# A change to a kernel

A Trainium2 kernel in raw Bass. Each change is traced through the code before it is run; then its result is given, and at the end why.

## The inputs

From the reference program:

~~~python
D_MODEL = 1024
BATCH = 1
SEQ = 256
DEPTH = 1
N_MEM = 256
EPS = 1e-6
S5_WIDTH = D_MODEL // 2
S5_GROUP = 16
S5_GROUPS = S5_WIDTH // S5_GROUP
S5_STATE = 64
DT_MIN = 1e-3
DT_MAX = 1e-1
M_WIDTH = D_MODEL // 2
M_HEADS = 4
M_HEAD_DIM = M_WIDTH // M_HEADS
M_CONV = 4
M_CHUNK = 128
X_HEADS = 4
X_HEAD_DIM = D_MODEL // X_HEADS
D_FF = ((8 * D_MODEL // 3 + 255) // 256) * 256
FFN_CONV = 3
IN_WIDTHS = (S5_WIDTH, M_WIDTH, M_WIDTH, M_WIDTH, M_WIDTH, M_HEADS, M_HEADS, 2 * D_MODEL)
IN_WIDTH = sum(IN_WIDTHS)
DEPTH_2 = 2
Q_BLOCK = 128
LN_EPS = 1e-5
RMS_EPS = 1e-5
N_BUCKETS = 32
MAX_DISTANCE = 2048
N_BIAS_COLS = 16
A_HEADS = 4
A_QK = 64
A_V = 128
B_PAIRS = ((128, 1), (512, 4), (2048, 16))
B_HEADS = 4
B_DIM = 64
C_HEADS = 8
C_KV_GROUPS = 2
C_DIM = 64
CMP_LEN = 32
CMP_STRIDE = 16
CMP_HIDDEN = 256
SLC_BLOCK = 64
SLC_TOP_N = 16
SLC_Q_CHUNK = 32
WIN_SIZE = 512
D_HEADS = 8
D_Q_LORA = 384
D_KV_LORA = 256
D_NOPE = 64
D_ROPE = 32
D_V = 64
ROPE_THETA = 10000.0
CONV_W = 3
def setup_inputs(seed=0):
    out = dict(first_inputs(seed))
    for name, value in second_inputs(seed + 1).items():
        if name != "x":
            out[name + "_2"] = value
    return out
def setup_inputs(seed=0):
    import zlib
    import numpy as np
    out = dict(_drawn_inputs(seed))
    spreads = {}
    factors = {'s5_lam_re': 64.0,
     's5_lam_im': 41.72,
     's5_b_re': 60.504,
     's5_b_im': 59.528,
     's5_c_re': 58.384,
     's5_c_im': 59.496,
     's5_log_dt': 43.184,
     's5_b_glu': 8.0,
     'm_conv_b': 8.0,
     'm_b_i': 8.0,
     'm_norm_g': 4.997,
     'b_gate': 8.0,
     'x_norm_g': 8.0,
     'mem_norm_g': 8.0,
     'f_norm_g': 3.629,
     'f_conv_b': 7.372,
     'ev_lambda_2': 3.395,
     'ev_subln_2': 8.0,
     'od_cmp_pe_2': 8.0,
     'od_q_norm_2': 8.0,
     'od_kv_norm_2': 8.0,
     'ffn_conv_b_2': 8.0}
    for name, (base, spread) in spreads.items():
        noise = np.random.default_rng([zlib.crc32(name.encode()), seed]).standard_normal(out[name].shape)
        drawn = base * np.exp(spread * noise) if base else spread * noise
        out[name] = jnp.asarray(drawn.astype(out[name].dtype))
    for name, factor in factors.items():
        out[name] = (out[name] * factor).astype(out[name].dtype)
    return out
~~~

## The kernel

This version passes the check below. Parts that the changes do not touch are left out, as marked.

~~~python
import math
from contextlib import ExitStack
import concourse.bass as bass
from concourse import mybir
F32 = mybir.dt.float32
F32R = mybir.dt.float32r
BF16 = mybir.dt.bfloat16
I32 = mybir.dt.int32
ACT = mybir.ActivationFunctionType
ALU = mybir.AluOpType
AX = mybir.AxisListType
P = 128
SEQ, D, NT, KD = 256, 1024, 2, 8
H4, DH = 4, 128
S5N = 16
FF = 2816
FT = FF // P
FI = FT // 2
RING = 6
RAW = 3
SLOT = 2048
NEG = -1.0e30
RMS_EPS_1, RMS_EPS_2, LN_EPS = 1e-6, 1e-5, 1e-5
ALPHA = 4.0 ** 0.25
# ... lines 25 to 30 stand in the diff
C_ID, C_FLIP, C_TRI, C_ONE, C_MASK, C_HALF, C_ROPE, C_END = 0, 128, 256, 384, 512, 640, 642, 706
VECS = [
    [("mix_norm_g", 8), ("x_norm_g", 8), ("mem_norm_g", 8), ("f_norm_g", 8), ("m_conv_w", 32), ("m_conv_b", 8),
     ("s5_b_glu", 4), ("s5_d", 4), ("m_norm_g", 4), ("b_gate", 16), ("ev_subln_2", 1), ("od_q_norm_2", 3),
     ("od_kv_norm_2", 2)],
    [("s5_lam_re", 16), ("s5_lam_im", 16), ("od_cmp_pe_2", 32), ("f_conv_b", 44)],
    [("f_conv_w01", 88)],
    [("f_conv_w2", 44), ("ffn_conv_b_2", 44)],
    [("ffn_conv_w_20", 66)],
    [("ffn_conv_w_21", 66)],
    [("ln_g_2", 32), ("ln_b_2", 32)],
]
VROWS = [sum(n for _, n in vs) for vs in VECS]
class Sem:
    def __init__(self, h):
        self.h, self.made, self.seen = h, 0, {}
    def inc(self, n=1):
        self.made += n
        return self.h, n
    def last(self):
        return self.h, self.made
    def at(self, n):
        return self.h, n
    def next(self, who, n=1):
        self.seen[who] = self.seen.get(who, 0) + n
        return self.h, self.seen[who]
def bc(ap, axis, shape):
    return ap.unsqueeze(axis).broadcast_to(shape)
def shaped(a, dims):
    if len(dims) == 1:
        return a
    names = "abcd"[:len(dims)]
    return a.rearrange(f"p ({' '.join(names)}) -> p {' '.join(names)}", **dict(zip(names[1:], dims[1:])))
class Kernel:
    def __init__(self, nc, ins, out):
        self.nc, self.I, self.out = nc, ins, out
        self.T, self.A, self.V, self.G, self.S = nc.tensor, nc.scalar, nc.vector, nc.gpsimd, nc.sync
        self.ctx = ExitStack()
        sem = self.sem
        self.s_act, self.s_dve, self.s_pool = sem("s_act_step"), sem("s_dve_step"), sem("s_pool_step")
        self.s_filled = [sem(f"s_filled{b}") for b in range(8)]
        self.s_drained = [sem(f"s_drained{b}") for b in range(8)]
        self.bank_free, self.fills = [None] * 8, [0] * 8
        self.rot = 0
        self.s_x0, self.s_x1, self.s_cst, self.s_zb = sem("s_x0_in"), sem("s_x1_in"), sem("s_constants_in"), sem("s_zeros_made")
        self.s_mem, self.s_vec, self.s_s5in = sem("s_mem_in"), sem("s_vec_in"), sem("s_s5_in")
        self.s_gb, self.s_lp, self.s_w2 = sem("s_gate_bias_in"), sem("s_lambda_in"), sem("s_w2_in")
        self.s_oh, self.s_brow, self.s_flip = sem("s_onehot_in"), sem("s_bias_row_out"), sem("s_flip_in")
        self.s_rows = [sem(f"s_rows{i}_in") for i in range(2)]
        self.s_ring = [sem(f"s_ring{i}_in") for i in range(RING)]
        self.s_raw = [sem(f"s_raw{i}_in") for i in range(RAW)]
        self.s_out = sem("s_out")
        self.s_whi1, self.s_wlo1 = sem("s_w1_high"), sem("s_w1_low")
        self.s_hi, self.s_lo, self.s_unit = sem("s_w_high"), sem("s_w_low"), sem("s_unit_done")
        self.s_ss, self.s_var, self.s_std, self.s_rstd = sem("s_sumsq"), sem("s_var"), sem("s_std"), sem("s_rstd")
        self.s_xa, self.s_xv, self.s_xn = sem("s_xnorm_act"), sem("s_xnorm_dve"), sem("s_tile_normed")
        self.s_xrow, self.s_ln = sem("s_x_gain_in"), sem("s_x_quarter_normed")
        self.s_hhi = sem("s_h_high")
        self.s_tap, self.s_gelu, self.s_prod, self.s_ghi, self.s_g = sem("s_tap"), sem("s_gelu"), sem("s_product"), sem("s_g_high"), sem("s_gated")
        self.s_max, self.s_tb, self.s_final, self.s_zero = sem("s_row_max"), sem("s_table"), sem("s_final_norm"), sem("s_zeros")
        self.s_lam, self.s_lexp, self.s_subln = sem("s_lambda"), sem("s_lambda_exp"), sem("s_subln")
        self.s_diff, self.s_nsa = sem("s_differential_heads"), sem("s_nsa_heads")
        self.s_xs, self.s_rot, self.s_gates = sem("s_blocks"), sem("s_rotated"), sem("s_gates")
        self.setup_memory()
    def sem(self, name):
        return Sem(self.ctx.enter_context(self.nc.semaphore(name)))
    def sb(self, name, shape, dt=F32):
        return self.ctx.enter_context(self.nc.sbuf_tensor(name, shape, dt))
    def setup_memory(self):
        nc = self.nc
        self.X = self.sb("X", [P, NT, D])[:, :, :]
        self.hT = self.sb("hT", [P, KD, SEQ])[:, :, :]
        self.rowsb = self.sb("rowsb", [P, 2, D])
        self.cst = self.sb("cst", [P, C_END])
        self.vecT = self.sb("vecT", [P, len(VECS), P])
# ... lines 106 to 112 stand in the diff
                self.over1[name] = c.enter_context(nc.sbuf_tensor(f"early_{name}_parts", [P, *dims], F32R))
        self.early = ExitStack()
        self.ring = self.early.enter_context(nc.sbuf_tensor("ring", [P, RING, SLOT], F32))
        self.memT = self.early.enter_context(nc.sbuf_tensor("memT", [P, KD, SEQ], F32))[:, :, :]
        self.ar = self.early.enter_context(nc.sbuf_tensor("arena", [P, 32 * 1024], F32))
        self.arena_cols = 32 * 1024
        self.ps = self.ctx.enter_context(nc.psum_tensor("ps", [P, 8, 512], F32))
        self.ident = self.cst[:, C_ID:C_ID + P]
        self.ones = self.cst[:, C_ONE:C_ONE + P]
        self.smalls = 0
        self.asked = self.sm(1)
    def sm(self, n):
        a = self.small[:, self.smalls:self.smalls + n]
        self.smalls += n
        assert self.smalls <= 1024
        return a
    def place(self, at, *dims):
        n = math.prod(dims)
        assert at + n <= self.arena_cols, (at, n)
        return shaped(self.ar[:, at:at + n], dims)
    def cols(self, name, n):
        for b, vs in enumerate(VECS):
            r = 0
            for m, k in vs:
                if m == name:
                    return self.vecT[:, b, r:r + n]
                r += k
    def col(self, name, i):
        return self.cols(name, i + 1)[:, i:i + 1]
    def a1(self, ins):
        ins.then_inc(*self.s_act.inc())
        self.A.wait_ge(*self.s_act.last())
    def v1(self, ins):
        ins.then_inc(*self.s_dve.inc())
        self.V.wait_ge(*self.s_dve.last())
    def g1(self, ins):
        ins.then_inc(*self.s_pool.inc())
        self.G.wait_ge(*self.s_pool.last())
    def done(self, eng, ins, s):
        ins.then_inc(*s.inc())
        eng.wait_ge(*s.last())
    def take(self, *banks):
        for b in banks:
            if self.bank_free[b] is not None:
                self.T.wait_ge(*self.bank_free[b])
                self.bank_free[b] = None
    def filled(self, mm, b, also=(), by=None):
        by = by or self.s_filled[b]
        mm.then_inc(*by.inc())
        return self.fill(b, by, also)
    def fill(self, b, by, also=()):
        self.fills[b] += 1
        f = (b, self.fills[b], by.last())
        for a in (b, *also):
            self.bank_free[a] = self.drained(f)
        return f
    def full(self, fill):
        return fill[2]
    def drained(self, fill):
        return self.s_drained[fill[0]].at(fill[1])
    def drain(self, eng, ins, fill):
        ins.then_inc(self.s_drained[fill[0]].h, 1)
        eng.wait_ge(*self.drained(fill))
    def next_bank(self, banks=TAIL):
        self.rot = (self.rot + 1) % len(banks)
        return banks[self.rot]
    def act_rms(self, src, dst, scratch, ss, second=None):
        A = self.A
        self.a1(A.activation(scratch, src[:, 0, :], ACT.Square, accum_out=ss[:, 0:1]))
        if second is not None:
            A.wait_ge(*second)
        self.done(A, A.activation(scratch, src[:, 1, :], ACT.Square, accum_out=ss[:, 1:2]), self.s_ss)
        self.act_root(ss)
        if dst is not None:
            A.wait_ge(*self.s_rstd.next("A"))
            self.done(A, A.activation(dst[:, 0, :], src[:, 0, :], ACT.Copy, scale=ss[:, 0:1]), self.s_xa)
    def act_ask(self, func):
        self.a1(self.A.activation(self.asked, self.zb[:, 0:1], func))
    def act_root(self, ss):
        A = self.A
        A.wait_ge(*self.s_var.next("A"))
        self.done(A, A.activation(ss, ss, ACT.Sqrt), self.s_std)
    def dve_rms(self, src, dst, ss, n, eps):
        V = self.V
        V.wait_ge(*self.s_ss.next("V"))
        self.dve_rstd(ss, n, eps)
        self.done(V, V.tensor_scalar(dst[:, 1, :], src[:, 1, :], ss[:, 1:2], None, ALU.mult), self.s_xv)
    def dve_root(self, ss, n, eps):
        self.dve_var(ss, n, eps)
        self.V.wait_ge(*self.s_std.next("V"))
    def dve_var(self, ss, n, eps):
        self.done(self.V, self.V.tensor_scalar(ss, ss, 1.0 / n, eps, ALU.mult, ALU.add), self.s_var)
    def dve_rstd(self, ss, n, eps):
        self.dve_root(ss, n, eps)
        self.done(self.V, self.V.reciprocal(ss, ss), self.s_rstd)
    def pe_wait_normed(self):
        self.T.wait_ge(*self.s_xa.next("T"))
        self.T.wait_ge(*self.s_xv.next("T"))
    def pe_transposes(self, src, kt=KD, banks=TAIL):
        T, out = self.T, []
        for k0 in range(0, kt, 2):
            b = self.next_bank(banks)
            self.take(b)
            for kk in range(min(2, kt - k0)):
                for t in range(NT):
                    mm = T.transpose(self.ps[:, b, (2 * kk + t) * P:(2 * kk + t + 1) * P],
                                     src[:, t, (k0 + kk) * P:(k0 + kk + 1) * P], self.ident)
            out.append(self.filled(mm, b))
        return out
    def act_drain_gain(self, fills, dst, gain, kt=KD):
        A = self.A
        for i, k0 in enumerate(range(0, kt, 2)):
            if k0 % 4 == 0:
                continue
            A.wait_ge(*self.full(fills[i]))
            n = min(2, kt - k0)
            for kk in range(n):
                src = self.ps[:, fills[i][0], kk * SEQ:(kk + 1) * SEQ]
                ins = A.activation(dst[:, k0 + kk, :], src, ACT.Copy, scale=self.col(gain, k0 + kk))
                if kk == n - 1:
                    self.drain(A, ins, fills[i])
                else:
                    self.a1(ins)
    def dve_drain_gain(self, fills, dst, gain, kt=KD):
        V = self.V
        for i, k0 in enumerate(range(0, kt, 2)):
            if k0 % 4:
                continue
            V.wait_ge(*self.full(fills[i]))
            n = min(2, kt - k0)
            for kk in range(n):
                src = self.ps[:, fills[i][0], kk * SEQ:(kk + 1) * SEQ]
                ins = V.tensor_scalar(dst[:, k0 + kk, :], src, self.col(gain, k0 + kk), None, ALU.mult)
                if kk == n - 1:
                    self.drain(V, ins, fills[i])
                else:
                    self.v1(ins)
    def dve_drain_plain(self, fills, dst, kt=KD):
        V = self.V
        for i, k0 in enumerate(range(0, kt, 2)):
            V.wait_ge(*self.full(fills[i]))
            self.drain(V, V.tensor_copy(dst[:, k0:k0 + 2, :], self.ps[:, fills[i][0], :].rearrange("p (a n) -> p a n", a=2)), fills[i])
    def pe_wait_drained(self, fills):
        for f in fills:
            self.T.wait_ge(*self.drained(f))
    def block1_memory(self):
        p = self.place
        self.Tr, self.Ti, self.Ttmp = p(0, S5N, SEQ), p(4096, S5N, SEQ), p(29800, S5N, P)
        self.M, self.Mt = p(15408, 8, SEQ), p(17456, 2, SEQ)
        self.ySr, self.yGr, self.yMr, self.Mr = (self.over1[n][:, :, :, :] for n in ("yS", "yG", "yM", "M"))
        self.W1, self.W1scr = p(8192, NT, D), p(10240, D)
        self.VR, self.LD = p(11264, len(VECS), P), p(12160, P)
        self.qk, self.dg, self.E, self.ST = p(8192, 8, SEQ), p(10240, 8, P), p(11264, 8, P), p(12288, 8, P)
        self.N, self.kw, self.C = p(13312, 8, 132), p(14368, 4, P), p(14880, 4, 132)
        self.Sw, self.h8, self.Tn, self.sq = self.dg, p(25704, 8, P), p(11264, 4, 132), p(12288, 8, P)
        self.W5 = [p(8192 + i * 1024, 4, SEQ) for i in range(7)]
        self.sg, self.yG = p(8192, 4, SEQ), p(9216, 4, SEQ)
        self.uT, self.yS, self.yM = p(15408, 4, SEQ), p(16432, 4, SEQ), p(17456, 4, SEQ)
        self.qkp = p(18480, 8, SEQ + 3)
        self.va, self.o = p(20552, 2, H4, 132), p(21608, 2, 512)
        self.gates, self.memscr = p(22632, 16, SEQ), p(22632, D)
        self.BT = [p(26728 + i * 512, 4, P) for i in range(2)]
        self.Bf = [p(27752 + i * 512, S5N, 32) for i in range(2)]
        self.Cs = self.Bf
        self.Cn, self.Ct = [p(28776 + i * 512, 4, 2, 64) for i in range(2)], p(28776, S5N, 32)
        self.vX = self.hT.rearrange("p k n -> p (k n)").rearrange("p (t d) -> p t d", t=NT)
        self.kX = self.rowsb[:, :, :].rearrange("p a (b c) -> p (a b) c", c=SEQ)
        self.MEM = self.rowsb[:, :, :]
        self.ld2 = self.sm(2)
        sm16 = lambda: self.sm(S5N)
        self.logdt, self.dt, self.ex, self.r = sm16(), sm16(), sm16(), sm16()
        self.gif = self.sm(16).rearrange("p (c n) -> p c n", c=2)
    def early_units(self):
        I = self.I
        w_in, wkv = I["w_in"][0], I["x_wkv"][0]
        hT, mT = self.hT, self.memT
        u = [("F", w_in, 512, hT, KD, 256, 256)]
        u += [("T", w_in, 2560, hT, KD, 8, 8)]
        u += [("F", w_in, 512 + c * 256, hT, KD, 256, 256) for c in range(1, 4)]
        u += [("F", w_in, c * 256, hT, KD, 256, 256) for c in range(2)]
        u += [("T", w_in, 1536 + c * 256, hT, KD, 256, 256) for c in range(2)]
        u += [("T", w_in, 2048 + c * 256, hT, KD, 256, 256) for c in range(2)]
        u += [("F", w_in, 2568 + c * 256, hT, KD, 256, 256) for c in range(8)]
        u += [("F", wkv, c * 256, mT, KD, 256, 256) for c in range(4)]
        values = [("T", wkv, D + c * 256, mT, KD, 256, 256) for c in range(4)]
        u += values[0:3]
        u += [("F", I["s5_w_glu"][0], 0, self.ySr, 4, 512, 256)]
        u += values[3:4]
        u += [("F", I["w_br_s5"][0], c * 512, self.yGr, 4, 512, 256) for c in range(2)]
        u += [("F", I["w_br_m"][0], c * 512, self.yMr, 4, 512, 256) for c in range(2)]
        u += [("T", I["w_out"][0], c * 256, self.Mr, KD, 256, 256) for c in range(4)]
        self.eu = u
        self.eu_fills = [None] * len(u)
        self.split1 = (26, 28, 29, 30, 31, 32, 33, 34, 35)
        self.place1 = dict(zip(self.split1, (0, 1, 2, 0, 1, 2, 0, 1, 3)))
        self.before1 = {29: 26, 30: 26, 31: 28, 32: 29, 33: 30, 34: 31, 35: 31}
    def sync_loads(self):
        S, I = self.S, self.I
        S.dma_start(self.X[:, 0, :], I["x"][0, 0:P]).then_inc(*self.s_x0.inc(16))
        S.dma_start(self.X[:, 1, :], I["x"][0, P:2 * P]).then_inc(*self.s_x1.inc(16))
        S.dma_start(self.cst[:, :], I["cst"]).then_inc(*self.s_cst.inc(16))
        chunk = lambda a: a.rearrange("(m c) -> m c", c=P)
        flat = {
            "m_conv_w": I["m_conv_w"][0].rearrange("j (m c) -> (j m) c", c=P),
            "s5_d": chunk(I["s5_d"][0].rearrange("g h -> (g h)")),
            "od_cmp_pe_2": I["od_cmp_pe_2"][0].rearrange("a (j b) d -> (a j) (b d)", b=2),
            "s5_lam_re": I["s5_lam_re"][0].rearrange("(n g) p -> n (g p)", g=2),
            "s5_lam_im": I["s5_lam_im"][0].rearrange("(n g) p -> n (g p)", g=2),
            "f_conv_w01": I["f_conv_w"][0, 0:2].rearrange("j (m c) -> (j m) c", c=P),
            "f_conv_w2": chunk(I["f_conv_w"][0, 2]),
            "ffn_conv_b_2": I["ffn_conv_b_2"].rearrange("j (m c) -> (j m) c", c=P),
            "ffn_conv_w_20": I["ffn_conv_w_2"][0].rearrange("j (m c) -> (j m) c", c=P),
            "ffn_conv_w_21": I["ffn_conv_w_2"][1].rearrange("j (m c) -> (j m) c", c=P),
            "ln_g_2": I["ln_g_2"].rearrange("l j (m c) -> (l j m) c", c=P),
            "ln_b_2": I["ln_b_2"].rearrange("l j (m c) -> (l j m) c", c=P),
        }
        n = 0
        for b, vs in enumerate(VECS):
            r = 0
            for name, k in vs:
                src = flat[name] if name in flat else chunk(I[name][0])
                eng = S if n % 2 else self.A
                eng.dma_start(self.VR[r:r + k, b, :], src).then_inc(*self.s_vec.inc(16))
                r += k
                n += 1
        S.dma_start(self.ld2[0:S5N, :], I["s5_log_dt"][0].rearrange("(n g) -> n g", g=2)).then_inc(*self.s_vec.inc(16))
        self.sync_ring(0)
        S.wait_ge(*self.s_vec.last())
    def sync_block1(self):
        S, I = self.S, self.I
        for u in range(1, 7):
            self.sync_ring(u)
        S.dma_start(self.MEM, I["mem"][0].rearrange("(t p) d -> p t d", p=P)).then_inc(*self.s_mem.inc(16))
        for u in range(7, len(self.eu)):
            self.sync_ring(u)
    def ring_view(self, u):
        _, _, _, _, k, per, _ = self.eu[u]
        return shaped(self.ring[:, u % RING, 0:k * per], (k, per))
    def sync_ring(self, u):
        kind, w, c0, _, k, per, n = self.eu[u]
# ... lines 353 to 393 left out
    def act_split1(self, u):
# ... lines 395 to 397 left out
        for c in (slice(0, SLOT // 2), slice(SLOT // 2, SLOT)):
            self.done(self.A, self.A.copy(self.parts1(u)[:, 0, c], self.ring[:, u % RING, c]), self.s_whi1)
    def dve_split1(self, u):
        w, V = self.parts1(u), self.V
        for c in (slice(0, SLOT // 2), slice(SLOT // 2, SLOT)):
# ... lines 403 to 607 left out
    def act_block1(self):
# ... lines 609 to 658 left out
        self.act_part1(self.yS, self.ySr, slice(0, 3), "yS")
# ... lines 660 to 662 left out
        self.act_part1(self.yS, self.ySr, slice(3, 4), "yS")
# ... lines 664 to 668 left out
        sg = self.sg
        for hh in range(2):
# ... lines 671 to 674 left out
            self.a1(A.activation(sg[:, m, :], bank[:, 0, :], ACT.Sigmoid, bias=self.col("s5_b_glu", m)))
            self.drain(A, A.activation(sg[:, m + 1, :], bank[:, 1, :], ACT.Sigmoid, bias=self.col("s5_b_glu", m + 1)), f)
        for hh in range(2):
            A.wait_ge(*self.s5sem["glu"].at(hh + 1))
            self.act_part1(self.yG, self.yGr, slice(2 * hh, 2 * hh + 2), "yG")
# ... lines 680 to 731 left out
    def act_s5_gelu(self, c4):
        A = self.A
        A.wait_ge(*self.drained(self.s5y_fills[c4]))
        self.done(A, A.activation(self.yS[:, c4, :], self.yS[:, c4, :], ACT.Gelu_apprx_tanh), self.s5sem["y"])
    def dve_block1(self):
# ... lines 737 to 777 left out
        self.dve_part1(self.yS, self.ySr, slice(0, 3), "yS")
        self.dve_s5_y(3)
        self.dve_split1(26)
        self.dve_part1(self.yS, self.ySr, slice(3, 4), "yS")
        self.dve_part1(self.yM, self.yMr, slice(0, 4), "yM")
        self.dve_split1(28)
        sg = self.sg
        for hh in range(2):
            c = slice(2 * hh, 2 * hh + 2)
            V.wait_ge(*self.drained(self.eu_fills[26][hh]))
            self.done(V, V.tensor_tensor(self.yG[:, c, :], self.yS[:, c, :], sg[:, c, :], ALU.mult), s5["glu"])
        for hh in range(2):
            self.dve_part1(self.yG, self.yGr, slice(2 * hh, 2 * hh + 2), "yG")
# ... lines 791 to 897 left out
    def dve_s5_scan(self, c4):
# ... lines 899 to 915 left out
        for m in range(4):
            rr = self.r[:, 4 * c4 + m:4 * c4 + m + 1].broadcast_to([P, SEQ])
# ... lines 918 to 925 left out
    def dve_s5_y(self, c4):
        v, f = self.V, self.s5y_fills[c4]
        v.wait_ge(*self.full(f))
        self.drain(v, v.scalar_tensor_tensor(self.yS[:, c4, :], self.uT[:, c4, :], self.col("s5_d", c4), self.ps[:, f[0], 0:256],
# ... lines 930 to 966 left out
    def dve_conv_qk(self, i):
# ... lines 968 to 971 left out
        v1(v.tensor_scalar(qk[:, i, :], qkp[:, i, 0:SEQ], self.col("m_conv_w", i), self.col("m_conv_b", i), ALU.mult, ALU.add))
        for j in range(1, 4):
            ins = v.scalar_tensor_tensor(qk[:, i, :], qkp[:, i, j:j + SEQ], self.col("m_conv_w", 8 * j + i), qk[:, i, :],
# ... lines 975 to 1004 left out
        self.done(v, v.tensor_tensor(N[:, 4:8, 0:129], N[:, 4:8, 0:129], T[:, :, 0:129], ALU.add), m["num"])
        den, h8 = self.den, self.h8
        v.wait_ge(*m["absden"].next("V"))
        v1(v.tensor_tensor(den, den, self.em, ALU.max))
        v1(v.reciprocal(den, den))
        v1(v.tensor_tensor(h8, N[:, :, 0:P], bc(den, 2, [P, 8, P]), ALU.mult))
        v.wait_ge(*self.drained(self.eu_fills[9][0]))
        v.wait_ge(*self.drained(self.eu_fills[10][0]))
        v1(v.tensor_tensor(h8, h8, self.o.rearrange("p c (h d) -> p (c h) d", h=4), ALU.mult))
        v1(v.tensor_tensor(self.sq, h8, h8, ALU.mult))
        v1(v.tensor_reduce(self.ss_m, self.sq, AX.X, ALU.add))
        self.dve_root(self.ss_m, DH, RMS_EPS_1)
        v1(v.reciprocal(self.ss_m, self.ss_m))
        self.done(v, v.tensor_tensor(h8, h8, bc(self.ss_m, 2, [P, 8, P]), ALU.mult), m["h"])
    def pool_block1(self):
        G, I = self.G, self.I
        for b in self.Bf:
            self.g1(G.memset(b, 0.0))
        for i, name in enumerate(("s5_b_re", "s5_b_im")):
            v = I[name][0].rearrange("(n g) p h -> g p n h", g=2)
            for g in range(2):
                G.dma_start(self.Bf[i][64 * g:64 * g + 64, :, 16 * g:16 * g + 16], v[g]).then_inc(*self.s_s5in.inc(16))
        for i, name in enumerate(("s5_c_re", "s5_c_im")):
            v = I[name][0].rearrange("(c m) h p -> (m h) c p", c=4)
            for g in range(2):
                G.dma_start(self.Cn[i][:, :, g, :], v).then_inc(*self.s_s5in.inc(16))
        G.dma_start(self.gbias[:, 0:4], I["m_b_i"][0].partition_broadcast(P)).then_inc(*self.s_gb.inc(16))
        G.dma_start(self.gbias[:, 4:8], I["m_b_f"][0].partition_broadcast(P)).then_inc(*self.s_gb.inc(16))
        self.done(G, G.memset(self.qkp[:, :, 0:3], 0.0), self.s_pads)
        self.done(G, G.memset(self.va[:, :, :, 128:129], 1.0), self.s_pads)
        self.pool_s5_tables()
    def pool_s5_tables(self):
        g, g1 = self.G, self.g1
        g.wait_ge(*self.s5sem["w"].next("G"))
        g1(g.memset(self.Tr[:, :, 0:1], 1.0))
        g1(g.memset(self.Ti[:, :, 0:1], 0.0))
        pr, wi, w2 = self.pr, self.wi, self.w2c
        for e in range(8):
            m = 1 << e
            lo, hi, sh = slice(0, m), slice(m, 2 * m), [P, S5N, m]
            Wr, Wi, tm = bc(pr, 2, sh), bc(wi, 2, sh), self.Ttmp[:, :, 0:m]
            g1(g.tensor_tensor(self.Tr[:, :, hi], self.Tr[:, :, lo], Wr, ALU.mult))
            g1(g.tensor_tensor(tm, self.Ti[:, :, lo], Wi, ALU.mult))
            g1(g.tensor_tensor(self.Tr[:, :, hi], self.Tr[:, :, hi], tm, ALU.subtract))
            g1(g.tensor_tensor(self.Ti[:, :, hi], self.Tr[:, :, lo], Wi, ALU.mult))
            g1(g.tensor_tensor(tm, self.Ti[:, :, lo], Wr, ALU.mult))
            ins = g.tensor_tensor(self.Ti[:, :, hi], self.Ti[:, :, hi], tm, ALU.add)
            if e == 7:
                self.done(g, ins, self.s5sem["tab"])
                continue
            g1(ins)
            g1(g.tensor_tensor(w2, pr, wi, ALU.mult))
            g1(g.tensor_tensor(pr, pr, pr, ALU.mult))
            g1(g.tensor_tensor(wi, wi, wi, ALU.mult))
            g1(g.tensor_tensor(pr, pr, wi, ALU.subtract))
            g1(g.tensor_tensor(wi, w2, w2, ALU.add))
    def block1(self):
        sem = self.sem
        self.s5sem = {n: sem(f"s_s5_{n}") for n in ("ld", "w", "tab", "cn", "x", "y", "glu", "merged", "yS_hi", "yS_lo", "yG_hi", "yG_lo", "yM_hi",
                                                     "yM_lo", "M_hi", "M_lo")}
        self.mls = {n: sem(f"s_mlstm_{n}") for n in ("g", "lse", "lf", "dg", "e", "eexp", "wst", "wexp", "conv", "silu", "num", "absden", "h")}
        self.s_pads = sem("s_pads")
        self.block1_memory()
        self.early_units()
        self.ss_x, self.ss_mem, self.ss_m = self.sm(NT), self.sm(NT), self.sm(8)
        self.wi, self.pr, self.w2c, self.cr, self.ci = (self.sm(S5N) for _ in range(5))
        self.gbias = self.sm(8)
        self.g16 = self.sm(16).rearrange("p (c n) -> p c n", c=2)
        self.ig, self.fx = self.g16[:, :, 0:4], self.g16[:, :, 4:8]
        self.lse, self.lf = (self.sm(8).rearrange("p (c n) -> p c n", c=2) for _ in range(2))
        self.bcum, self.gtot, self.a8 = self.sm(8), self.sm(8), self.sm(8)
        self.amax, self.rm, self.mp = self.sm(4), self.sm(8), self.sm(8)
        self.iw, self.em, self.wst, self.den = self.sm(8), self.sm(8), self.sm(4), self.sm(8)
        self.sync_loads()
        self.pe_block1()
        self.sync_block1()
        self.act_block1()
        self.dve_block1()
        self.pool_block1()
    def late_memory(self):
# ... lines 1085 to 1092 stand in the diff
            with ExitStack() as c:
                c.enter_context(self.nc.sbuf_tensor(f"below{at}", [P, at], F32))
                self.over[at] = c.enter_context(self.nc.sbuf_tensor(f"parts{at}", [P, 2, SLOT], F32R))
        self.ar = self.sb("arena_late", [P, self.arena_cols])
        self.hparts = (self.hTr[:, 0], self.hTr[:, 1])
        self.att_at, self.bt_at = 0, self.arena_cols - NCLS * 256
    def late_units(self):
        I = self.I
        self.lu = lu = []
        def unit(w, c0, k=KD, per=256, split=True):
            lu.append(((k, per), lambda v: [(v, w.rearrange("(k p) n -> p k n", p=P)[:, :, c0:c0 + per])], 1, split))
            return len(lu) - 1
        def ffn(w_up, w_down, first, then=()):
            up, down = w_up.rearrange("(k p) n -> p k n", p=P), w_down.rearrange("(k p) n -> p k n", p=P)
            at, then = {}, list(then)
            def add(n, i):
                if n == "d":
                    lu.append(((2, D), lambda v: [(v, down[:, 2 * i:2 * i + 2, :])], 1, True))
                else:
                    c0 = 256 * (i + FI * (first if n == "a" else 1 - first))
                    lu.append(((KD, 256), lambda v: [(v, up[:, :, c0:c0 + 256])], 1, True))
                at[n, i] = len(lu) - 1
            for i in range(2):
                add("a", i)
                add("b", i)
            for i in range(2, FI - 1):
                add("d", i - 2)
                add("a", i)
                if i in (4, 6, 8) and then:
                    then.pop(0)()
                add("b", i)
            for n, i in (("a", FI - 1), ("d", FI - 1), ("b", FI - 1), ("d", FI - 3), ("d", FI - 2)):
                add(n, i)
            return at
        def way_out(w, k=KD):
            at = {c: unit(w, c * 256, k) for c in WAY_OUT}
            return [at[c] for c in range(4)]
        wk = I["od_w_in_2"][0].rearrange("(k p) n -> p k n", p=P)
        self.u_wq = [unit(I["x_wq"][0], c * 256) for c in range(4)]
        self.u_wo = way_out(I["x_wo"][0])
        self.ev_order = [4, 5, 8, 0, 1, 2, 3, 6, 7, *range(9, 15)]
        at = {}
        def ev(c):
            at[c] = unit(I["ev_w_in_2"][0], c * 256)
        self.u_ffn = [ffn(I["f_w_up"][0], I["f_w_down"][0], 0, [lambda c=c: ev(c) for c in self.ev_order[0:3]])]
        for c in self.ev_order[3:]:
            ev(c)
        self.u_ev = [at[c] for c in range(15)]
        self.u_evo = way_out(I["ev_w_out_2"][0], 6)
        self.u_od = []
        def od(c, n):
            self.u_od.append(unit(I["od_w_in_2"][0], 1280 + c, per=n))
        self.u_ffn.append(ffn(I["ffn_w_up_2"][0], I["ffn_w_down_2"][0], 1,
                              [lambda c=c, n=n: od(c, n) for c, n in ((0, 256), (256, 256), (512, 184))]))
        self.u_kv = []
        for kv in range(2):
            lu.append(((KD, 256), lambda v, kv=kv: [
                (v[:, :, 64 * j:64 * j + 64], wk[:, :, 512 + 128 * kv + 64 * (j // 2):576 + 128 * kv + 64 * (j // 2)])
                for j in range(4)], 4, True))
            self.u_kv.append(len(lu) - 1)
        self.u_q, self.u_k, self.u_uq, self.u_cmp = [], [], [], []
        def queries(i):
            lu.append(((KD, 2, 2, 64), lambda v: [
                (v[:, :, m, g, :], wk[:, :, g * 256 + (2 * i + m) * 64:g * 256 + (2 * i + m) * 64 + 64])
                for m in range(2) for g in range(2)], 4, True))
            self.u_q.append(len(lu) - 1)
        def keys(i):
            lu.append(((KD, 256), lambda v, c0=768 + 128 * i: [
                (v[:, :, 128 * b:128 * b + 128], wk[:, :, c0 + 256 * b:c0 + 128 + 256 * b]) for b in range(2)], 2, True))
            self.u_k.append(len(lu) - 1)
        def compress(i):
            kv, half = divmod(i, 2)
            w1 = I["od_cmp_w1_2"][0, kv].rearrange("(j p) n -> p j n", p=P)
            lu.append(((8, 256), lambda v: [(v, w1[:, 8 * half:8 * half + 8, :])], 1, False))
            self.u_cmp.append(len(lu) - 1)
        queries(0)
        self.u_uq.append(unit(I["od_w_uq_2"][0], 0, 3, 512, False))
        queries(1)
        compress(0)
        keys(0)
# ... lines 1173 to 1180 left out
        at = {c: unit(I["od_w_out_2"][0], c * 256) for c in WAY_OUT[1:]}
# ... lines 1182 to 1196 left out
        self.aside, self.before = {}, {}
# ... lines 1198 to 1223 left out
    def raw_view(self, u):
        dims = self.lu[u][0]
        return shaped(self.raw[:, u % RAW, 0:math.prod(dims)], dims)
# ... lines 1227 to 1231 left out
        S = self.S
# ... lines 1233 to 1265 left out
    def pe_parts(self, u):
        s, dims = self.split_no[u], self.lu[u][0]
        self.T.wait_ge(*self.s_lo.at(2 * s + 2))
        return tuple(shaped(a, dims) for a in self.parts_of(u))
# ... lines 1270 to 1275 left out
    def pe_late(self, u, kind, xT, ready=None, between=None, bank=None):
        T = self.T
        dims, _, _, split = self.lu[u]
        if split:
            wh, wl = self.pe_parts(u)
            if len(dims) == 4:
# ... lines 1282 to 1287 left out
        k = dims[0]
        halves, fills = max(1, math.prod(dims[1:]) // 256), []
# ... lines 1290 to 1409 left out
    def new_ffn(self, l, at):
        self.ff, self.ff_kind, self.ff_base = self.u_ffn[l], 1 if l == 0 else 2, FI * l
        self.y = [[self.place(at + 1024 * p + 512 * j, 2, SEQ) for j in range(2)] for p in range(2)]
        self.g32 = [self.place(at + 2048 + 512 * p, 2, SEQ) for p in range(2)]
# ... lines 1414 to 1581 left out
    def dve_conv(self, n, i, cols):
# ... lines 1583 to 1585 left out
        for m in range(2):
            for d, tap in ((1, 1), (2, 0)):
                ins = V.scalar_tensor_tensor(y[:, m, d:SEQ], bank[:, m, 0:SEQ - d], cols(tap, n, 2 * i + m), y[:, m, d:SEQ],
# ... lines 1589 to 1629 left out
        S = self.scores(i)
# ... lines 1631 to 1776 left out
        S, rb = self.S, self.I["rel_bias_2"]
# ... lines 1778 to 1877 left out
    def cross_attention(self):
        W, scr = self.place(6144, NT, D), self.place(18432, D)
        qT, y = self.place(4096, 8, SEQ), self.place(6144, NT, D)
# ... lines 1881 to 1910 left out
        S = self.S
# ... lines 1912 to 2038 left out
    def even_layer(self):
        p = self.place
        qa, ka, va = p(4096, 8, SEQ), p(6144, 4, SEQ), p(7168, NT, 512)
        B = [[p(8192 + i * 2048, 4, SEQ), p(9216 + i * 2048, 2, SEQ), p(9728 + i * 2048, 2, SEQ)] for i in range(3)]
# ... lines 2043 to 2286 left out
    def odd_layer(self):
        at = [4096]
        def take(*dims):
            a = self.place(at[0], *dims)
            at[0] += math.prod(dims)
            assert at[0] <= self.bt_at
            return a
        qT, kT, vv = take(2, 4, SEQ), take(2, SEQ), take(NT, 2, P)
        self.Gt = Gt = take(NT, 696)
        self.tmp8 = self.place(at[0], 8, 64)
        cqT, ckT = take(3, SEQ), take(2, SEQ)
        uq, qf, kf, vm = take(NT, 768), take(NT, 8, P), take(NT, 8, P), take(NT, 512)
        KS = self.place(0, 4, SEQ)
# ... lines 2300 to 2303 left out
        qfT, kfT = take(8, SEQ), take(8, SEQ)
        XS = shaped(kfT.rearrange("p h n -> p (h n)")[:, 0:64 * NCMP], (2, 16, 2, NCMP))
        y = self.hT.rearrange("p k n -> p (k n)").rearrange("p (t d) -> p t d", t=NT)
        w2 = shaped(self.hT.rearrange("p k n -> p (k n)")[:, 0:512], (2, 2, 128))
# ... lines 2308 to 2348 left out
        for m in range(2):
            mm = T.matmul(self.ps[:, 0, 0:30], w2[:, 0, m, :], hid[:, 0, m, :], start=m == 0, stop=m == 1)
        kcf = self.filled(mm, 0)
        for g in range(2):
            for m in range(2):
                mm = T.matmul(self.ps[0:NCMP, 1, 64 * g:64 * g + 64], hid[:, 1, m, NCMP * g:NCMP * g + NCMP], w2[:, 1, m, 0:64],
# ... lines 2355 to 2431 left out
        for kv in range(2):
            for d in range(2):
                src = self.I["od_cmp_w2_2"][0, kv].rearrange("(k p) n -> p k n", p=P)
                G.dma_start(w2[:, kv, :, 64 * d:64 * d + 64], src).then_inc(*self.s_w2.inc(16))
# ... lines 2436 to 2465 left out
    def dve_blocks(self, kv, f, KS, XS):
# ... lines 2467 to 2469 left out
        self.drain(V, V.tensor_copy(KS[64:128, 2 * kv:2 * kv + 2, 0:SEQ - 1], bank[64:128, :, 1:SEQ]), f)
# ... lines 2471 to 2560 left out
        S, X = self.S, self.X
# ... lines 2562 to 2606 left out
def kernel(**inputs):
# ... lines 2608 to 2619 left out
    out = nc.dram_tensor("out", (1, SEQ, D), F32, kind="ExternalOutput").ap()
# ... lines 2621 to 2623 left out
~~~

## The check

Each version is built for the chip and then run in the instruction-level simulator with its race detector on. The run must end, and the outputs must be finite and agree with the reference within bounds. A version can fail by a data race, a semaphore race, a deadlock, NaN or inf, wrong values, a read of memory that it has not written, or a refusal by the build. The simulator fills memory that was never written with NaN and refuses most reads of bytes that still belong to an earlier tile.

## Change 1, to the kernel above

~~~diff
--- before.py
+++ after.py
@@ -25,6 +25,7 @@
 LAM_INIT = 0.8 - 0.6 * math.exp(0.0)
 NCMP = 15
 NCLS = 21
+LINE = 16
 WAY_OUT = (0, 1, 3, 2)
 REV = 383
 TAIL = (4, 5, 6, 7)
@@ -106,7 +107,7 @@
         self.small = self.sb("small", [P, 1024])
         self.zb = self.sb("zb", [P, 512], BF16)
         self.over1 = {}
-        for name, at, dims in (("w0", 18480, [2, SLOT]), ("w1", 4096, [2, SLOT]), ("w2", 27752, [2, SLOT]), ("w3", 8192, [2, SLOT]), ("yS", 29800, [2, 4, SEQ]),
+        for name, at, dims in (("w0", 18480, [2, SLOT]), ("w1", 4096 + LINE, [2, SLOT]), ("w2", 27760, [2, SLOT]), ("w3", 8192 + LINE, [2, SLOT]), ("yS", 29824, [2, 4, SEQ]),
                                ("yG", 13312, [2, 4, SEQ]), ("yM", 10240, [2, 4, SEQ]), ("M", 0, [2, KD, SEQ])):
             with ExitStack() as c:
                 c.enter_context(nc.sbuf_tensor(f"under_{name}", [P, RING * SLOT + KD * SEQ + at], F32))
@@ -1085,8 +1086,10 @@
         self.early.close()
         self.raw = self.sb("raw", [P, RAW, SLOT])
         self.w2p = self.sb("w_parts", [P, 2, 2, SLOT], F32R)
+        self.sb("pad_x", [P, LINE])
         self.hTr = self.sb("hT_parts", [P, 2, KD, SEQ], F32R)[:, :, :, :]
         self.gTr = self.sb("gT_parts", [P, 2, 2, 2, SEQ], F32R)
+        self.sb("pad_arena", [P, LINE])
         self.arena_cols = 26624
         self.over = {}
         for at in (4096, 8192, 12288, 16384):
~~~

### Trace

1. The hunks, in order.
   - `LINE = 16` is a new constant: 16 fp32 columns, 64 bytes.
   - The `over1` table moves early F32R windows over the arena: w1 4096 to 4112, w2 27752 to 27760, w3 8192 to 8208, yS 29800 to 29824. Names, shapes and semaphores stay.
   - `late_memory` gains `pad_x` and `pad_arena`, [128, 16] each, around `hTr` and before the late arena.

2. Address base. Each window is placed after `under_{name}` of `RING * SLOT + KD * SEQ + at` columns. The early stack places ring (12288), memT (2048) and then `ar`, so a window starts at arena column `at`. With `[2, SLOT]` = 4096 columns, the new ranges are w1 4112–8208, w2 27760–31856, w3 8208–12304, and yS (2048 columns) 29824–31872. All end below 32768. The `p(...)` views of `block1_memory` did not move.

3. Late space. raw 6144 + parts 8192 + hTr 4096 + gTr 2048 + arena 26624 = 47104 columns, equal to the early total; the pads make 47136. Outside them: X 2048, hT 2048, rowsb 2048, cst 706, vecT 896, small 1024, zb 256 = 9026. Total 56162 × 4 = 224,648 bytes. The Trainium skill's SBUF page gives 224 KiB active, 229,376 bytes, with about 208 KiB usable after a descriptor carveout. The passing code's 224,520 bytes already exceeds 208 KiB, so that carveout is not what binds this build. Another 128 bytes leaves 4,728 below the physical size.

4. Late windows. `over[at]` is formed by `below{at}` after the second pad, at the same point where `arena_late` is allocated. Both bases shift together, and the largest window ends at 16384 + 4096 = 20480 of 26624. Aligned.

5. yS and w2. Does the yS tail 31848–31872 meet a live view? The highest placed view is `Ttmp`, ending at 31848, so nothing lies there but w2's tail to 31856. w2 first serves unit 29, with `before1` 29: 26, and unit 26 is the reader of yS parts. That existing dependency covers the overlap.

6. w3. It serves only unit 35. Its new columns 12288–12304 touch `ST`, `h8`'s scratch `sq` and earlier W5 buffers, all of the earlier phases; yG parts start at 13312. Its overlap with yM parts (10240–12288) was there before and is named by `before1` 35: 31. Nothing new is live there.

7. w1 at its first use. `split1` and `place1` give unit 28 to place 1. Its halves are high 4112–6160 and low 6160–8208. The view `self.sg = p(8192, 4, SEQ)` occupies 8192–9216. Sixteen columns, 8192–8208, now belong both to the low half of unit 28 and to `sg[:, 0, 0:16]`. Before the change the window ended exactly at 8192. Is sg live while unit 28's parts are?

8. DVE issues `self.dve_split1(28)`, then `V.wait_ge(*self.drained(self.eu_fills[26][hh]))`, then reads `sg`. Its second chunk, `slice(SLOT // 2, SLOT)`, reaches low columns 1024–2047, ending at 8208. ACT writes `sg[:, m, :]` with `ACT.Sigmoid` through `a1`, for hh = 0 into 8192–8448. In the printed code the sigmoid depends on unit 26's bank; PE needs unit 26's weights and the yS parts for that, all produced before `dve_split1(28)` on DVE. No printed wait makes ACT's sigmoid follow the low half of unit 28. The DVE wait on `drained` stands after the split, so it does not order the split either. ACT lines 664–668 are left out.

9. Consequences. Two engines write the same 64 bytes per partition with no printed ordering. If ACT lands last, low[k=3, 496:512] holds sigmoids when PE multiplies unit 28, since PE needs yG parts, which need sg. If DVE lands last, the gate reads weight residues. Even an ordering wait in the left-out lines would leave the values wrong, because both contents are needed at once.

10. Later uses of w1. Unit 31 follows unit 28 (`before1` 31: 28), whose reads need yG and hence finished sg reads; unit 34 follows 31. Those close.

11. Weighing. Space, w2, w3, yS and the late windows hold. The w1 tail over sg is certain as an overlap. An unordered DVE write against an ACT write is forecast to be reported by the race detector first; wrong values are the fallback.

Verdict before the run: it fails with a data race (chance of passing: 4 in 100).

### Result

The version failed with a data race.

~~~text
RaceCondition: Single-core race (core 0)
WRITE(arena) without proper synchronization with prior op WRITE(early_w1_parts) which is DVE instruction #269, but this WRITE is only synchronized with DVE instructions through #266.
Prior Instruction I-2114 : DVE TensorTensor wait:S[s_w1_high]>=4 out=[dt.float32r@early_w1_parts_set+3072:[[4096, 128], [1, 1024]]] in=[dt.float32@ring_set+9216:[[12288, 128], [1, 1024]], dt.float32@early_w1_parts_set+1024:[[4096, 128], [1, 1024]]] op=AluOpType.subtract  update:S[s_w1_low]++1
Current Instruction I-1444 : ACT Activation wait:S[s_filled4]>=11 out=[dt.float32@arena_set+8192:[[32768, 128], [1, 256]]] in=[dt.float32@ps_set+2048:[[4096, 128], [1, 256]], dt.float32@vecT_set+72:[[896, 128], [1, 1]], 1, 0] func=ActivationFunctionType.Sigmoid  update:S[s_act_step]++1
~~~

## Trying a fix

Steps 7 to 9 found it. DVE's prior write at `early_w1_parts` offset 3072 covers arena 7184 to 8208; ACT's `Sigmoid` writes `arena` 8192 to 8448 synchronized only through DVE #266, not #269. Both contents must coexist, so `sg` needs separate columns: the dead `BT` pair's 26728 to 27752 fits.

~~~diff
--- before.py
+++ after.py
@@ -268,5 +268,5 @@
         self.Sw, self.h8, self.Tn, self.sq = self.dg, p(25704, 8, P), p(11264, 4, 132), p(12288, 8, P)
         self.W5 = [p(8192 + i * 1024, 4, SEQ) for i in range(7)]
-        self.sg, self.yG = p(8192, 4, SEQ), p(9216, 4, SEQ)
+        self.sg, self.yG = p(26728, 4, SEQ), p(9216, 4, SEQ)
         self.uT, self.yS, self.yM = p(15408, 4, SEQ), p(16432, 4, SEQ), p(17456, 4, SEQ)
         self.qkp = p(18480, 8, SEQ + 3)
~~~

`sg` gets 1024 columns between the end of `gates` at 26728 and w2 at 27760, so w1 no longer meets it and all shifted windows stay. The sigmoid waits for unit 26 on PE, by which time PE's reads of `BT` are likely finished. The remaining risks are a left-out late use of `BT` and a second overlap of w1 or w3 hidden by the first stop. No space is added. Chance of passing: 86 in 100.

The patched version passed the check.

The patched version passed, though it was not run on a chip. This cures the fault by separating the addresses and adds no wait. It keeps every moved window and both pads, and gives up no part of the change. Calling the `BT` pair "dead" and its reads "likely finished" rested on left-out lines; the run reported no conflict there. Starting `w1` at 4096 again would also part it from `sg`, but would take back that window's shift. That both contents must coexist holds for the printed order, in which `self.dve_split1(28)` stands before the multiplies that read `sg`. Moving the split behind them might also have served, so separate columns were not shown to be the only cure; that order was not run.

## Why change 1 failed

The race message shows the rule that decides the case: when two engines write the same bytes, one write must be ordered after the other. Order alone would not save the values here, because with the split where it stands the first content is still needed when the second is written. Before the change no such order was needed, because the `w1` window ended at 8192, exactly where `sg` began, and disjoint addresses protected the same instructions.

The kernel would be wrong on a chip too. The Trainium skill's overview says engines run in parallel and calls unsynchronized access to the same memory a real hazard.

The trace in hindsight. The forecast of the first run was right. Step 7 decided it by finding the shared columns, and step 8 supplied the missing order. The window ends, the 56162-column total, the 224,648 bytes and the 4,728 left over recount correctly.

Step 8 could not see the left-out ACT lines. The message settles that they hold no sufficient wait. The patched version keeps both pads and all the moved windows, so the doubts over space, yS, w2 and w3 close in the simulator. No second fault appeared.

To carry over. When a window laid over an arena is shifted, recompute its range and compare it with every view and window placed there. An overlap is a fault only where the contents are live at the same time, the accesses are not ordered, or a read meets bytes that still belong to an earlier tile. Where windows used to abut exactly, a 16-column shift can put two engines' unordered writes on the same bytes.
